# A change to a kernel

A Trainium2 kernel in raw Bass. Each change is traced through the code before it is run; then its result is given, and at the end why.

## The inputs

From the reference program:

~~~python
D_MODEL = 1024
BATCH = 1
SEQ = 256
DEPTH = 2
N_MIXERS = 2
DN_HEADS = 8
DN_HEAD_DIM = 128
DN_DIM = DN_HEADS * DN_HEAD_DIM
DN_CONV = 4
DN_CHUNK = 64
DN_IN = 4 * DN_DIM + 2 * DN_HEADS
MB_HEADS = 8
MB_HEAD_DIM = D_MODEL // MB_HEADS
MB_DIM = MB_HEADS * MB_HEAD_DIM
MB_BLOCK = 256
MB_TOPK = 3
MB_QCHUNK = 16
D_FF = 4 * D_MODEL
RMS_EPS = 1e-6
N_DN_LAYERS = (DEPTH + 1) // 2
N_MB_LAYERS = DEPTH // 2
DEPTH_2 = 1
CHUNK = 64
Q_BLOCK = 128
MEM_LEN = 256
HEAD_DIM = 64
BR_W = 512
N_BRANCH = 4
A_HEADS = BR_W // (2 * HEAD_DIM)
F_HEADS = BR_W // HEAD_DIM
CONV_W = BR_W
CONV_K = 31
SC_W = BR_W
SC_K = 3
IN_COLS = 3 * BR_W + (3 * BR_W + F_HEADS) + 2 * CONV_W + 3 * SC_W
X_HEADS = 4
X_HEAD_DIM = 128
X_W = X_HEADS * X_HEAD_DIM
D_FF_2 = 2816
FFN_K = 3
EPS = 1e-6
_drawn_inputs = setup_inputs
def setup_inputs(seed=0):
    out = dict(first_inputs(seed))
    for name, value in second_inputs(seed + 1).items():
        if name != "x":
            out[name + "_2"] = value
    return out
def setup_inputs(seed=0):
    import zlib
    import numpy as np
    out = dict(_drawn_inputs(seed))
    spreads = {}
    factors = {'dn_out_norm_g': 3.51,
     'b_fgt_2': 33.992,
     'lam_q1_2': 7.963,
     'lam_k1_2': 5.698,
     'lam_k2_2': 5.034,
     'diff_norm_2': 2.888,
     'b_glu_2': 8.0,
     'conv_dw_b_2': 4.078,
     'conv_ln_g_2': 2.929,
     'conv_ln_b_2': 8.0,
     'b_gate_2': 8.0,
     'ffn_dw_b_2': 3.634,
     'mlp_norm_g': 2.805}
    for name, (base, spread) in spreads.items():
        noise = np.random.default_rng([zlib.crc32(name.encode()), seed]).standard_normal(out[name].shape)
        drawn = base * np.exp(spread * noise) if base else spread * noise
        out[name] = __import__('jax').numpy.asarray(drawn.astype(out[name].dtype))
    for name, factor in factors.items():
        out[name] = (out[name] * factor).astype(out[name].dtype)
    return out
~~~

## The kernel

This version passes the check below. Parts that the changes do not touch are left out, as marked.

~~~python
from contextlib import ExitStack
import concourse.bass as bass
from concourse import mybir
F32 = mybir.dt.float32
F32R = mybir.dt.float32r
I32 = mybir.dt.int32
ALU = mybir.AluOpType
ACT = mybir.ActivationFunctionType
AX = mybir.AxisListType.X
P = 128
T = 256
NT = T // P
D = 1024
KT = D // P
# ... lines 15 to 21 left out
    def __init__(self, sem, value, step=0):
        self.sem, self.value, self.step = sem, value, step
# ... lines 24 to 28 left out
        self.sem, self.count = sem, 0
# ... lines 30 to 40 left out
        self.bank, self.n, self.step, self.ps = bank, n, step, bank.ps
        self.filled, self.freed = bank.filled, bank.freed
# ... lines 43 to 47 left out
        self.ps, self.filled, self.freed, self.count = ps, filled, freed, 0
# ... lines 49 to 57 left out
        self.sem, self.n = sem, 0
# ... lines 59 to 66 left out
        self.acc, self.ready, self.parts = acc, ready, parts
        self.uba, self.uss, self.squares, self.on_d, self.y = uba, uss, squares, on_d, y
        self.pe_cum, self.dve_cum, self.uc, self.last = pe_cum, dve_cum, uc, last
        self.pe_turn, self.act_copy, self.ahead, self.rows = pe_turn, act_copy, ahead, rows
class Block:
    def __init__(self, U, use=None, dst=None, tokens=False, scale=1.0, uses=None):
        self.U, self.use, self.dst, self.tokens, self.scale, self.uses = U, use, dst, tokens, scale, uses
# ... lines 74 to 79 left out
        self.parts, self.ready = parts, ready
# ... lines 81 to 85 left out
        self.e, self.diff, self.ready = e, diff, ready
# ... lines 87 to 90 left out
def build(nc, A, out):
    ctx = ExitStack()
    with ctx:
        def sb(name, shape, dt=F32, c=ctx):
# ... lines 95 to 105 stand in the diff
        gain = sb("gain", [P, 2, D])
        smh, sml = (x.rearrange("p a b t -> p (a b t)").rearrange("p (k n) -> p k n", k=KT) for x in (hhi, hlo))
# ... lines 108 to 114 stand in the diff
        masks = sb("masks", [P, 768])
# ... lines 116 to 122 stand in the diff
        dn_x = sb("dn_x", [P, 512])
# ... lines 124 to 131 stand in the diff
            banks.append(Bank(ps, sem(f"filled{b}"), sem(f"freed{b}")))
        G, O = banks[:4], banks[4:]
# ... lines 134 to 151 left out
        mem_in = sem("mem_in")
# ... lines 153 to 157 left out
        d2t = Signal(sem("d2t"))
# ... lines 159 to 166 stand in the diff
        state = {"U": 0}
# ... lines 168 to 187 left out
        def load(sp, U, src, n=0, i=0):
# ... lines 189 to 195 left out
        def split_hi(act, U, n=0, i=0):
            V = U + AHEAD
            if not n and V >= total_units:
                return
            s = V % RING
            r = V % RAW
            act.wait_ge(raw_in[r], 16 * (V // RAW + 1) + (16 * (n // RAW) * i if n else 0))
            if V >= RING:
                act.wait_ge(unit_begun, at_unit(V - RING + 2, n, i))
            nc.scalar.activation(whi[:, s, :], raw[:, r, :], ACT.Copy).then_inc(hi_ready, 1)
        def split_lo(dve, U, n=0, i=0):
            V = U + AHEAD
            if not n and V >= total_units:
                return
            s = V % RING
            dve.wait_ge(hi_ready, at_unit(V + 1, n, i))
            nc.vector.tensor_tensor(wlo[:, s, :], raw[:, V % RAW, :], f32(whi[:, s, :]),
                                    ALU.subtract).then_inc(lo_ready, 1)
# ... lines 214 to 223 left out
        def first_split_lo(dve, half):
# ... lines 225 to 227 left out
                dve.wait_ge(first_hi.sem, first_hi.value)
# ... lines 229 to 234 stand in the diff
                tiles = [(f, k) for f in range(2) for k in range(4 * half, 4 * half + 4)]
# ... lines 236 to 262 left out
        def mm3(pe, o, shi, slo, mhi, mlo, first, last, begins_unit=False):
            ins = pe.matmul(o, shi, mhi, start=first, stop=False, skip_group_check=True)
            if begins_unit:
                ins.then_inc(unit_begun, 1)
            pe.matmul(o, shi, mlo, start=False, stop=False, skip_group_check=True)
            return pe.matmul(o, slo, mhi, start=False, stop=last, skip_group_check=True)
        sm_hi, sm_lo = Signal(sem("sm_hi")), Signal(sem("sm_lo"))
# ... lines 270 to 275 stand in the diff
            ins.then_inc(use.filled, 1)
        def narrow_copy(act, use, n):
            act.wait_ge(use.filled, use.n + 1)
            nc.scalar.activation(head_rows[0:n, 0:T], use.ps[0:n, 0:T], ACT.Copy).then_inc(use.freed, 1)
# ... lines 280 to 306 left out
        def gemm_features(pe, U, use, ahi, alo, n=0, i=0, kts=KT, wk0=0, begins=True, norm=None):
            s = U % RING
            pe.wait_ge(lo_ready, at_unit(U + 1, n, i))
            if use.n:
                pe.wait_ge(use.freed, use.at(i))
            wh, wl = wview(whi, s, KT), wview(wlo, s, KT)
            if norm:
                after_norm_product(pe, use, wh, wl, ahi, alo, norm)
                return
            for f, k in [(f, k) for f in range(2) for k in range(kts)]:
                fs = slice(f * P, (f + 1) * P)
                ins = mm3(pe, use.ps[:, f * T:(f + 1) * T], wh[:, wk0 + k, fs], wl[:, wk0 + k, fs],
                          ahi[:, k, :], alo[:, k, :], f == 0 and k == 0,
                          f == 1 and k == kts - 1, begins and f == 0 and k == 0)
            ins.then_inc(use.filled, 1)
        def wide_sums(use):
            return use.ps[:, :].rearrange("p (x t) -> p x t", x=2)
        def wide_features(pe, U, uses, n=0, i=0, norm=None, between=None):
            s = U % RING
# ... lines 326 to 335 stand in the diff
# ... lines 336 to 365 left out
        def copy_low(act, dst, uses, copied, i=0, f=None):
# ... lines 367 to 375 left out
        def add_low(dve, dst, uses, copied, i=0, f=None):
# ... lines 377 to 380 left out
        def features_part(pe, U, use, ahi, alo, first, last):
            s = U % RING
            if first == 0:
                pe.wait_ge(lo_ready, U + 1)
                if use.n:
                    pe.wait_ge(use.freed, use.n)
            wh, wl = wview(whi, s, KT), wview(wlo, s, KT)
            for n in range(first, last):
                f, k = n // KT, n % KT
                fs = slice(f * P, (f + 1) * P)
                ins = mm3(pe, use.ps[:, f * T:(f + 1) * T], wh[:, k, fs], wl[:, k, fs], ahi[:, k, :], alo[:, k, :],
# ... lines 392 to 398 stand in the diff
                if tok.n:
                    pe.wait_ge(tok.freed, tok.n)
            wh, wl = wview(whi, s, KT), wview(wlo, s, KT)
            o, ts = tok.ps[:, t * T:(t + 1) * T], slice(t * P, (t + 1) * P)
            for half in range(2):
                pe.wait_ge(norm.hi[2 * t + half].sem, norm.hi[2 * t + half].value)
                for k in range(4 * half, 4 * half + 4):
                    ins = pe.matmul(o, xhi[:, k, ts], wh[:, k, :], start=(t == 0 and k == 0), stop=False,
                                    skip_group_check=True)
                    if t == 0 and k == 0:
                        ins.then_inc(unit_begun, 1)
                    pe.matmul(o, xhi[:, k, ts], wl[:, k, :], start=False, stop=False, skip_group_check=True)
            for half in range(2):
                part = norm.parts[2 * t + half]
                pe.wait_ge(part.freed, part.n + 1)
                for k in range(4 * half, 4 * half + 4):
                    ins = pe.matmul(o, xlo[:, k, ts], wh[:, k, :], start=False, stop=(t == 1 and k == KT - 1),
                                    skip_group_check=True)
            if t == 1:
                ins.then_inc(tok.filled, 1)
# ... lines 419 to 439 left out
        def gemm_tokens(pe, U, use, ahi, alo, between=None):
# ... lines 441 to 454 left out
        def gemm_rows(pe, U, uses, ahi, alo, first=False, last=False, n=0, i=0):
# ... lines 456 to 472 left out
        def gemm_rows_by_tile(pe, Us, uses, operands, ready, first=False, between=None, late=None):
            for t in range(NT):
# ... lines 475 to 498 left out
# ... lines 499 to 505 stand in the diff
# ... lines 506 to 539 left out
        x_tile, ba_in, fg_in = [sem("x_in0"), sem("x_in1")], sem("ba_in"), sem("fg_in")
# ... lines 541 to 548 left out
        conv_y = common[:, 5752:5752 + 1024].rearrange("p (f t) -> p f t", f=4)
# ... lines 550 to 564 left out
        def load_gain(pool, g, units=0):
# ... lines 566 to 729 left out
        def act_hand_over(act, norm, last, kv=None):
# ... lines 731 to 741 left out
        def dve_hand_over(dve, add, norm, last, kv=None):
# ... lines 743 to 756 left out
        def pe_hand_over(pe, norm, kv=None, spare=0, ahead=None):
# ... lines 758 to 888 left out
        bm = chains_of(common[:, 6144:8192])
        dk = [common[:, 8192 + 512 * p_:8704 + 512 * p_].rearrange("p (h n) -> p h n", h=4) for p_ in range(2)]
        xt = [v.rearrange("p (h n) -> p h n", h=4) for v in (common[:, 9216:9728], dn_x[:, :])] + dk
        at = [v.rearrange("p (h n) -> p h n", h=4) for v in (extra[:, 6240:6752], extra[:, 6752:7264],
                                                             head_rows[:, :], masks[:, 0:512])]
# ... lines 894 to 903 left out
        HALF_ROWS = [slice(0, 64), slice(64, P)]
# ... lines 905 to 916 left out
        def deltanet_in(norm):
            W = A["dn_w_in"][0]
# ... lines 919 to 952 left out
            def pe_in(pe):
                for u in range(12):
# ... lines 955 to 961 stand in the diff
# ... lines 962 to 1093 left out
        def deltanet_chains(proj):
            B = G + O
# ... lines 1096 to 1142 left out
            def free(pe, use):
                if use.n:
                    pe.wait_ge(use.freed, use.n)
# ... lines 1146 to 1156 left out
            def sub(use, hd, rows):
                return use.ps[rows, 64 * hd:64 * hd + 64]
# ... lines 1159 to 1167 left out
            def turn_blocks(pe, use, src):
                free(pe, use)
                for hd in range(4):
                    for rows in HALF_ROWS:
                        ins = pe.matmul(sub(use, hd, rows), src(hd, rows), ident[rows, rows], start=(hd == 0),
# ... lines 1173 to 1179 stand in the diff
                pe.matmul(uD[c].ps[:, :], lowerk, flat(dgu[c]), start=True, stop=True).then_inc(uD[c].filled, 1)
# ... lines 1181 to 1220 left out
            def pe_levels(pe):
                for s in range(5):
# ... lines 1223 to 1226 left out
                    for c in range(4):
                        pe.wait_ge(lv[s][c][0].freed, lv[s][c][0].n + 1)
                        four_blocks(pe, lv[s][c][1], lambda hd, b, rows: yb_[c][rows, hd, :],
                                    lambda hd, b, rows: xt[c][rows, hd, 0:64])
                for c in range(4):
# ... lines 1232 to 1254 stand in the diff
                    turn_four(pe, uV[g][0], lambda hd: vt_(g, hd, 0))
# ... lines 1256 to 1258 left out
                for g in range(2):
                    pe.wait_ge(lv[5][2 * g][1].freed, lv[5][2 * g][1].n + 1)
# ... lines 1261 to 1302 left out
            def act_keys(act, c):
                g, t = CH[c]
                n = 8 * t + 4 * g
                nc.scalar.activation(key_select[t][:, 4 * g:4 * g + 4, :], row_of[:, n:n + 4].unsqueeze(2).broadcast_to((P, 4, P)),
                                     ACT.Copy).then_inc(keys_spread[c].sem, 1)
            def act_key_rows(act):
                act.wait_ge(uT.filled, uT.n + 1)
                nc.scalar.activation(row_parts[:, 0:P], uT.ps[:, 0:P], ACT.Copy).then_inc(keys_hi.sem, 1)
            def act_ident(act, c):
                act.wait_ge(uG[c].freed, uG[c].n + 1)
                nc.scalar.activation(xt[c][:, :, 0:64], bc3(block_ident, 4), ACT.Copy).then_inc(ident_in[c].sem, 1)
# ... lines 1314 to 1322 stand in the diff
                nc.scalar.activation(xt[c][rows, :, 0:64], bc3(ident[rows, 0:64], 4), ACT.Copy)\
# ... lines 1324 to 1342 left out
            def act_levels(act):
                for s in range(6):
# ... lines 1345 to 1356 left out
# ... lines 1357 to 1363 stand in the diff
                act.wait_ge(use.filled, use.n + 1)
                nc.scalar.activation(flat(dst), use.ps[:, :], ACT.Copy).then_inc(use.freed, 1)
# ... lines 1366 to 1371 left out
            def act_output(act):
# ... lines 1373 to 1383 left out
                for g in range(2):
                    act_copy(act, st[g], uS[g])
# ... lines 1386 to 1391 stand in the diff
                act_output_squares(act, 1, 0)
# ... lines 1393 to 1399 stand in the diff
                        act.wait_ge(uY[g][pr].freed, uY[g][pr].n + 1)
                        nc.scalar.activation(parts[g][pr][0], ytmp(g, pr), ACT.Copy).then_inc(y_hi[g][pr].sem, 1)
# ... lines 1402 to 1404 left out
            def act_f(act):
                act_setup(act)
# ... lines 1407 to 1413 stand in the diff
# ... lines 1414 to 1478 left out
            def dve_levels(dve):
                def turn(s, c):
# ... lines 1481 to 1486 stand in the diff
# ... lines 1487 to 1490 left out
                        else:
                            nc.vector.tensor_copy(xt[c][HALF_ROWS[0], :, HALF_ROWS[1]], packed(use.ps[HALF_ROWS[0]]))\
# ... lines 1493 to 1500 stand in the diff
# ... lines 1501 to 1505 left out
            def dve_output(dve):
# ... lines 1507 to 1509 left out
                for g in range(2):
# ... lines 1511 to 1518 left out
                    for hd in range(4):
# ... lines 1520 to 1525 stand in the diff
                    nc.vector.tensor_tensor(flat(on[g][1]), uO1[g].ps[:, :], flat(qs[g]), ALU.add)\
                        .then_inc(uO1[g].freed, 1)
                for g in range(2):
                    hs = slice(4 * g, 4 * g + 4)
# ... lines 1530 to 1536 stand in the diff
# ... lines 1537 to 1579 left out
        def rows_gemm(W, operands, ready, inner=None):
# ... lines 1581 to 1607 left out
        def two(ap):
# ... lines 1609 to 1615 stand in the diff
                gemm_features(pe, b.U, b.use, ahi, alo, norm=norm)
        def block_copy(act, b):
            act.wait_ge(b.use.filled, b.use.n + 1)
            nc.scalar.activation(b.dst, b.use.ps[:, :], ACT.Copy, scale=b.scale).then_inc(b.use.freed, 1)
# ... lines 1620 to 1892 left out
        def moba(norm, WO):
            W = A["mb_w_in"][0]
# ... lines 1895 to 1902 left out
            for n in range(4):
                qu, ku, vu = (b.use for b in blocks[3 * n:3 * n + 3])
                heads.append(attend(
                    3 * n + 2, qu, ku, vu,
                    q=lambda x, t, n=n: tq(n, x, t),
# ... lines 1908 to 1914 stand in the diff
# ... lines 1915 to 2044 left out
        def block2(norm, gates0):
            W = A["w_in_2"][0]
# ... lines 2047 to 2053 left out
            CONV, SHORT, TRIO, MIX = 0, 4, 10, 22
            LN = MIX + 7
            S = []
# ... lines 2057 to 2076 left out
            def dve_short_conv(dve):
# ... lines 2078 to 2094 left out
                nc.vector.tensor_tensor(sbb, sbb, sy.rearrange("p f t -> p (f t)"), ALU.mult)\
# ... lines 2096 to 2107 stand in the diff
                act.wait_ge(b.use.filled, b.use.n + 1)
# ... lines 2109 to 2167 left out
            for item in order:
# ... lines 2169 to 2175 left out
                if item == 0:
                    for n in range(4):
# ... lines 2178 to 2181 left out
                        heads.append(attend(
# ... lines 2183 to 2185 left out
                            v=lambda x, t, views=views, width=width: views[2][:, t * T + width * x:
# ... lines 2187 to 2195 stand in the diff
                prods[j] += added.many(2)
# ... lines 2197 to 2268 left out
            def act_silu(act):
                act.wait_ge(ur.freed, ur.n + 1)
                for f in range(4):
                    ins = nc.scalar.activation(conv_y[:, f, :], conv_y[:, f, :], ACT.Silu,
# ... lines 2273 to 2282 stand in the diff
            def act_gate(act, e):
# ... lines 2284 to 2314 left out
            def pe_f(pe):
                for e, b in enumerate(S):
# ... lines 2317 to 2320 left out
                    elif e in branch_at:
                        j, half = branch_at[e]
                        for c in BRANCHES[half]:
                            n = 2 * half + c
# ... lines 2325 to 2331 stand in the diff
                        block_product(pe, b, norm=None if e else norm,
# ... lines 2333 to 2428 left out
            def pool_f(pool):
# ... lines 2430 to 2438 left out
# ... lines 2439 to 2445 stand in the diff
                block_product(pe, b, *xm)
            def act_f(act):
                act.wait_ge(b.use.filled, b.use.n + 1)
                dst = xk[:, 2 * j:2 * j + 2, :] if j < 2 else xv[:, :, 256 * (j - 2):256 * (j - 1)]
                nc.scalar.activation(dst, two(b.use.ps[:, :]), ACT.Copy).then_inc(b.use.freed, 1)
            return Part(pe=pe_f, act=act_f, last=b.use, y=b.U)
        def cross_attention(norm, kv):
            W = A["w_xq_2"][0]
# ... lines 2454 to 2458 left out
            a = attend(1, blocks[1].use, blocks[0].use, kv.last,
# ... lines 2460 to 2474 stand in the diff
# ... lines 2475 to 2488 left out
            def dve_f(dve):
# ... lines 2490 to 2495 left out
# ... lines 2496 to 2502 stand in the diff
# ... lines 2503 to 2613 left out
            def z_part(ap, f):
                return ap[:, f * T:(f + 1) * T]
            def pe_last(pe):
# ... lines 2617 to 2620 left out
                for f in range(2):
                    if z_uses[f].n:
# ... lines 2623 to 2630 stand in the diff
                act_block(act, z, 0)
                for f in range(2):
                    act.wait_ge(z_uses[f].filled, z_uses[f].n + 1)
# ... lines 2634 to 2655 left out
            def dve_last(dve):
# ... lines 2657 to 2659 left out
# ... lines 2660 to 2671 stand in the diff
                gemm_rows(pe, d0, acc, hhi[:, 0], hlo[:, 0], first=True)
# ... lines 2673 to 2794 left out
        mem_tiles = [qkv[:, f:f + 4, :].rearrange("p f t -> p (f t)") for f in (0, 16)]
# ... lines 2796 to 2836 stand in the diff
        block = ctx.enter_context(nc.Block())
        @block.sync
        def _(sp):
            x_r = A["x"][0].rearrange("(t p) n -> p t n", p=P)
            for t in range(NT):
                sp.dma_start(h[:, t, :], x_r[:, t, :]).then_inc(x_tile[t], 16)
# ... lines 2843 to 3069 left out
~~~

## The check

Each version is built for the chip and then run in the instruction-level simulator with its race detector on. The run must end, and the outputs must be finite and agree with the reference within bounds. A version can fail by a data race, a semaphore race, a deadlock, NaN or inf, wrong values, a read of memory that it has not written, or a refusal by the build. The simulator fills memory that was never written with NaN and refuses most reads of bytes that still belong to an earlier tile. The race detector takes semaphore waits and drains, with what follows from them, as order. Queue order serves between TensorE's matmuls and transposes, except in the row-tile case below; on another engine it does not order a compute instruction's write after an earlier compute instruction's read, whatever the distance. It also counts as data races, when nothing orders them, two engines on one PSUM bank and 32-partition quadrant, reads included; two matmuls from different row tiles of one tiling mode into one bank and quadrant; and two Pool instructions in which different Q7 cores both read or both write the same 16 partitions, the cores being counted from each operand's start partition. A wait on an engine's compute instruction covers its earlier compute instructions. Most reads of SBUF or PSUM bytes last written under another tensor's name are refused, padding included.

## Change 1, to the kernel above

~~~diff
--- before.py
+++ after.py
@@ -95,11 +95,17 @@
             return c.enter_context(nc.sbuf_tensor(name, shape, dt))
         def sem(name):
             return ctx.enter_context(nc.semaphore(name))
+        def f32(ap):
+            return ap.bitcast(F32)
         raw = sb("raw", [P, RAW, UNIT])
         whi = sb("whi", [P, RING, UNIT], F32R)
         wlo = sb("wlo", [P, RING, UNIT], F32R)
-        xparts = sb("xparts", [P, 2, KT, T], F32R)
-        xhi, xlo = xparts[:, 0], xparts[:, 1]
+        x_flat = sb("xparts", [P, 2 * KT * T + 16], F32R)
+        smo, mhalf, row_of = sb("smo", [P, 64]), sb("mhalf", [P, 32]), sb("row_of", [P, 16])
+        def x_views(at):
+            pair = x_flat[:, at:at + 2 * KT * T].rearrange("p (x k t) -> p x k t", x=2, k=KT)
+            return pair[:, 0], pair[:, 1], pair
+        x_wide, x_narrow = x_views(0), x_views(8)
         hhi = sb("hhi", [P, 2, 2, T], F32R)
         hlo = sb("hlo", [P, 2, 2, T], F32R)
         h = sb("h", [P, NT, D])
@@ -108,7 +114,6 @@
         smr = sb("smr", [P, KT, 16])
         ident = sb("ident", [P, P])
         ones = sb("ones", [P, P])
-        row_of = sb("row_of", [P, 16])
         staged_rows = sb("staged_rows", [P, 2, P])
         row_parts = sb("row_parts", [P, 2 * P], F32R)
         upper = sb("upper", [P, P])
@@ -116,7 +121,6 @@
         amask = masks[:, 0:384]
         fmask = masks[:, 384:768]
         dn_lower = sb("dn_lower", [P, P])
-        smo = sb("smo", [P, 64])
         sm = sb("sm", [P, 256])
         common = sb("common", [P, 9848])
         head_rows = sb("head_rows", [P, 512])
@@ -124,8 +128,12 @@
         dn_ctx = ExitStack()
         with dn_ctx:
             extra = sb("dn_extra", [P, 8192], F32, dn_ctx)
-        bhi = sb("bhi", [P, 16, T], F32R)
-        blo = sb("blo", [P, 16, T], F32R)
+        B_STEP = 16 * T + P
+        b_flat = sb("branches", [P, 2 * B_STEP - P + 16], F32R)
+        def b_views(at, n):
+            return [b_flat[:, at + B_STEP * part:at + B_STEP * part + n * T].rearrange("p (f t) -> p f t", f=n)
+                    for part in range(2)]
+        b_rows, b_moving = b_views(8, 8), b_views(16, 16)
         banks = []
         for b in range(8):
             ps = ctx.enter_context(nc.psum_tensor(f"bank{b}", [P, 512], F32))
@@ -159,8 +167,6 @@
         a2t = Signal(sem("a2t"))
         p2t = Signal(sem("p2t"))
         out_done = sem("out_done")
-        def f32(ap):
-            return ap.bitcast(F32)
         def bc3(ap, n):
             return ap.unsqueeze(1).broadcast_to((ap.shape[0], n, ap.shape[1]))
         stream = []
@@ -229,6 +235,7 @@
             nc.vector.tensor_tensor(wlo[:, 0, FIRST[half]], raw[:, 0, FIRST[half]], f32(whi[:, 0, FIRST[half]]),
                                     ALU.subtract).then_inc(lo_ready if half else first_lo.sem, 1)
         def first_product(pe, use, norm):
+            xhi, xlo, _ = x_narrow
             wh, wl = wview(whi, 0, KT), wview(wlo, 0, KT)
             pe.wait_ge(use.freed, use.n)
             for half in range(2):
@@ -270,6 +277,7 @@
         narrow_padded = sem("narrow_padded")
         tables_built = sem("tables_built")
         def narrow_product(pe, use):
+            xhi, xlo, _ = x_narrow
             for k in range(KT):
                 ins = mm3(pe, use.ps[:, 0:T], smh[:, k, :], sml[:, k, :], xhi[:, k, :], xlo[:, k, :], k == 0,
                           k == KT - 1)
@@ -326,10 +334,10 @@
             pe.wait_ge(lo_ready, at_unit(U + 1, n, i))
             wh, wl = wview(whi, s, KT), wview(wlo, s, KT)
             def low_weights(f, k, start):
-                return pe.matmul(uses[f].ps[:, 0:T], wl[:, k, f * P:(f + 1) * P], xhi[:, k, :], start=start, stop=False,
-                                 skip_group_check=True)
+                return pe.matmul(uses[f].ps[:, 0:T], wl[:, k, f * P:(f + 1) * P], x_wide[0][:, k, :], start=start,
+                                 stop=False, skip_group_check=True)
             def high_weights(f, k, stop):
-                return pe.matmul(wide_sums(uses[f]), wh[:, k, f * P:(f + 1) * P], xparts[:, :, k, :], start=False,
+                return pe.matmul(wide_sums(uses[f]), wh[:, k, f * P:(f + 1) * P], x_wide[2][:, :, k, :], start=False,
                                  stop=stop, skip_group_check=True)
             if norm:
                 for half in range(2):
@@ -392,7 +400,8 @@
                           n == 0, n == 2 * KT - 1, n == 0)
             if last == 2 * KT:
                 ins.then_inc(use.filled, 1)
-        def tile_product(pe, U, tok, norm, t):
+        def tile_product(pe, U, tok, norm, t, view):
+            xhi, xlo, _ = view
             s = U % RING
             if t == 0:
                 pe.wait_ge(lo_ready, U + 1)
@@ -499,7 +508,6 @@
                 if between and t == 0:
                     between(pe)
         nss, nms, nrs = sb("nss", [P, 48]), sb("nms", [P, 24]), sb("nrs", [P, 24])
-        mhalf = sb("mhalf", [P, 32])
         groups = [
             [A["dn_conv_w"][0].rearrange("j (k p) -> (j k) p", p=P), A["b_gate_2"][0].rearrange("(k p) -> k p", p=P)],
             [A["ffn_dw_2"][0].rearrange("j (k p) -> (j k) p", p=P)[0:128, :]],
@@ -955,7 +963,7 @@
                     if u == 0:
                         first_product(pe, uses[0], norm)
                     else:
-                        gemm_features(pe, units[u], uses[u], xhi, xlo)
+                        gemm_features(pe, units[u], uses[u], *x_narrow[:2])
                     if u == 0:
                         constants.pe(pe)
                         pe.wait_ge(sm_lo.sem, sm_lo.value)
@@ -1173,7 +1181,7 @@
                                         stop=(hd == 3), skip_group_check=True)
                 ins.then_inc(use.filled, 1)
             def pe_z(pe, j, a, b):
-                features_part(pe, z[j].U, z[j].use, xhi, xlo, a, b)
+                features_part(pe, z[j].U, z[j].use, *x_narrow[:2], a, b)
             def pe_decays(pe, c):
                 pe.wait_ge(gates_spread[c].sem, gates_spread[c].value)
                 free(pe, uD[c])
@@ -1232,23 +1240,37 @@
                     pe.wait_ge(lv[4][c][1].freed, lv[4][c][1].n + 1)
                     turn_blocks(pe, lv[4][c][2], lambda hd, rows: xt[c][rows, hd, 0:64])
                 first, second = HALF_ROWS
-                for c in range(4):
-                    use = lv[5][c][0]
+                def upper_ready(c):
                     pe.wait_ge(lv[4][c][2].freed, lv[4][c][2].n + 1)
-                    free(pe, use)
-                    for hd in range(4):
-                        ins = pe.matmul(sub(use, hd, second), bm[c][first, hd, second], xi_[c][first, hd, :],
-                                        start=(hd == 0), stop=(hd == 3), skip_group_check=True)
-                    ins.then_inc(use.filled, 1)
-                for c in range(4):
-                    use = lv[5][c][1]
+                    free(pe, lv[5][c][0])
+                def upper_block(c, hd):
+                    ins = pe.matmul(sub(lv[5][c][0], hd, second), bm[c][first, hd, second], xi_[c][first, hd, :],
+                                    start=(hd == 0), stop=(hd == 3), skip_group_check=True)
+                    if hd == 3:
+                        ins.then_inc(lv[5][c][0].filled, 1)
+                def lower_ready(c):
                     pe.wait_ge(lv[5][c][0].freed, lv[5][c][0].n + 1)
                     pe.wait_ge(moved[c].sem, moved[c].value)
-                    free(pe, use)
+                    free(pe, lv[5][c][1])
+                def lower_block(c, hd):
+                    ins = pe.matmul(sub(lv[5][c][1], hd, first), yb_[c][second, hd, :], xt[c][second, hd, second],
+                                    start=(hd == 0), stop=(hd == 3), skip_group_check=True)
+                    if hd == 3:
+                        ins.then_inc(lv[5][c][1].filled, 1)
+                for c in range(2):
+                    upper_ready(c)
                     for hd in range(4):
-                        ins = pe.matmul(sub(use, hd, first), yb_[c][second, hd, :], xt[c][second, hd, second],
-                                        start=(hd == 0), stop=(hd == 3), skip_group_check=True)
-                    ins.then_inc(use.filled, 1)
+                        upper_block(c, hd)
+                for c in range(2):
+                    upper_ready(c + 2)
+                    lower_ready(c)
+                    for hd in range(4):
+                        upper_block(c + 2, hd)
+                        lower_block(c, hd)
+                for c in range(2, 4):
+                    lower_ready(c)
+                    for hd in range(4):
+                        lower_block(c, hd)
             def pe_output(pe):
                 for g in range(2):
                     turn_four(pe, uK[g], lambda hd: kt_(g, hd, 0))
@@ -1314,9 +1336,6 @@
             def act_turned(act, c, use):
                 act.wait_ge(use.filled, use.n + 1)
                 nc.scalar.activation(flat(xi_[c]), use.ps[:, 0:256], ACT.Copy).then_inc(use.freed, 1)
-            def act_move_block(act, c):
-                rows = HALF_ROWS[1]
-                nc.scalar.activation(xt[c][rows, :, rows], xt[c][rows, :, 0:64], ACT.Copy).then_inc(moved[c].sem, 1)
             def act_clear_block(act, c):
                 rows = HALF_ROWS[1]
                 act.wait_ge(moved[c].sem, moved[c].value)
@@ -1357,7 +1376,6 @@
                     if s == 4:
                         for c in range(4):
                             act_turned(act, c, lv[s][c][2])
-                            act_move_block(act, c)
                 for c in range(4):
                     act_clear_block(act, c)
             def act_copy(act, dst, use):
@@ -1386,6 +1404,7 @@
                     act_copy(act, on[g][0], uO0[g])
                 act.wait_ge(uO0[0].freed, uO0[0].n + 1)
                 act_output_squares(act, 0, 0)
+                split_hi(act, z[2].U)
                 for g in range(2):
                     act_copy(act, uu[g][1], uU1[g])
                 act.wait_ge(uO0[1].freed, uO0[1].n + 1)
@@ -1393,7 +1412,6 @@
                 for g in range(2):
                     act.wait_ge(uO1[g].freed, uO1[g].n + 1)
                     act_output_squares(act, g, 1).then_inc(o_ss[g].sem, 1)
-                split_hi(act, z[2].U)
                 act_z(act, z[2], 2, ACT.Silu)
                 for g in range(2):
                     for pr in range(2):
@@ -1407,7 +1425,7 @@
                 act_levels(act)
                 act_output(act)
             parts = [[(hhi[:, pr], hlo[:, pr]) for pr in range(2)],
-                     [(xhi[:, 2 * pr:2 * pr + 2, :], xlo[:, 2 * pr:2 * pr + 2, :]) for pr in range(2)]]
+                     [tuple(x_[:, 2 * pr:2 * pr + 2, :] for x_ in x_wide[:2]) for pr in range(2)]]
             def ytmp(g, pr):
                 return yt[g][:, 512 * pr:512 * pr + 512].rearrange("p (f t) -> p f t", f=2)
             def link(dve, ins):
@@ -1481,6 +1499,10 @@
                     use = lv[s][c][1]
                     dve.wait_ge(use.freed, use.n + 1)
                     dve_turn(dve, s + 1, c)
+                def move_block(c):
+                    rows = HALF_ROWS[1]
+                    dve.wait_ge(lv[4][c][1].freed, lv[4][c][1].n + 1)
+                    nc.vector.tensor_copy(xt[c][rows, :, rows], xt[c][rows, :, 0:64]).then_inc(moved[c].sem, 1)
                 for s in range(6):
                     for c in range(4):
                         use = lv[s][c][1]
@@ -1493,8 +1515,12 @@
                                 .then_inc(use.freed, 1)
                         if s < 4 and c:
                             turn(s, c - 1)
+                        elif s == 4 and c:
+                            move_block(c - 1)
                     if s < 4:
                         turn(s, 3)
+                    elif s == 4:
+                        move_block(3)
                     if s < 2:
                         split_lo(dve, z[s].U)
             def dve_values(dve, g, t):
@@ -1520,6 +1546,7 @@
                         n = 4 * g + hd
                         ins = nc.vector.tensor_scalar(qs[g][:, hd, :], blk(uQS[g], hd), egc[:, 1, n:n + 1], None, ALU.mult)
                     ins.then_inc(uQS[g].freed, 1)
+                split_lo(dve, z[2].U)
                 for g in range(2):
                     dve.wait_ge(uQS[g].freed, uQS[g].n + 1)
                     dve.wait_ge(uO1[g].filled, uO1[g].n + 1)
@@ -1530,7 +1557,6 @@
                     dve.wait_ge(o_ss[g].sem, o_ss[g].value)
                     nc.vector.tensor_scalar(fo[:, :, hs], sso[:, :, hs], 1.0 / 128, EPS, ALU.mult, ALU.add)\
                         .then_inc(o_ms[g].sem, 1)
-                split_lo(dve, z[2].U)
                 for g in range(2):
                     hs = slice(4 * g, 4 * g + 4)
                     dve.wait_ge(o_rt[g].sem, o_rt[g].value)
@@ -1609,7 +1635,7 @@
             return ap.rearrange("p (f t) -> p f t", f=2)
         def block_of(W, c0, bank, dst=None, tokens=False, scale=1.0, row=0):
             return Block(U=unit(features(W, c0, row)), use=bank.use(), dst=dst, tokens=tokens, scale=scale)
-        def block_product(pe, b, ahi=xhi, alo=xlo, norm=None, between=None):
+        def block_product(pe, b, ahi=x_narrow[0], alo=x_narrow[1], norm=None, between=None):
             if b.tokens:
                 gemm_tokens(pe, b.U, b.use, ahi, alo, between)
             else:
@@ -1908,7 +1934,7 @@
                     k=lambda x, w, n=n: two(trio_views(n)[1])[:, x, 0:w],
                     v=lambda x, t, n=n: trio_views(n)[2][:, t * T + x * P:t * T + (x + 1) * P],
                     n_lane=2, kind="whole", slopes=lambda x, n=n: 2.0 ** -(2 * n + x + 1),
-                    ydst=lambda part, x, n=n: (bhi, blo)[part][:, 2 * n + x, :], vbanks=[G[2], G[3]],
+                    ydst=lambda part, x, n=n: b_rows[part][:, 2 * n + x, :], vbanks=[G[2], G[3]],
                     lbuf=lanes, banks=G if n == 3 else O))
             acc = [b.use() for b in O]
             ready = [a.ready for a in heads]
@@ -2096,12 +2122,12 @@
                     .then_inc(ys_d.sem, 1)
             def act_short_hi(act):
                 act.wait_ge(ys_d.sem, ys_d.value)
-                nc.scalar.activation(bhi[:, 12:16, :].rearrange("p f t -> p (f t)"), sbb, ACT.Copy)\
+                nc.scalar.activation(b_moving[0][:, 12:16, :].rearrange("p f t -> p (f t)"), sbb, ACT.Copy)\
                     .then_inc(ys_h.sem, 1)
             def dve_short_lo(dve):
                 dve.wait_ge(ys_h.sem, ys_h.value)
-                nc.vector.tensor_tensor(blo[:, 12:16, :].rearrange("p f t -> p (f t)"), sbb,
-                                        f32(bhi[:, 12:16, :].rearrange("p f t -> p (f t)")),
+                nc.vector.tensor_tensor(b_moving[1][:, 12:16, :].rearrange("p f t -> p (f t)"), sbb,
+                                        f32(b_moving[0][:, 12:16, :].rearrange("p f t -> p (f t)")),
                                         ALU.subtract).then_inc(ys_lo.sem, 1)
             def act_glu(act, j):
                 b = S[CONV + j]
@@ -2187,9 +2213,9 @@
                                                                               t * T + width * (x + 1)],
                             n_lane=4, kind="diff" if diff else "half", vbanks=[G[2], G[3]], lbuf=lanes,
                             extra_scores=None if diff else (lambda pe, o, x, t, m=m: gate_scores(pe, o, x, t, m)),
-                            ydst=(lambda part, _, n=n: (bhi, blo)[part][:, 2 * n:2 * n + 2, :].rearrange(
+                            ydst=(lambda part, _, n=n: b_moving[part][:, 2 * n:2 * n + 2, :].rearrange(
                                 "p f t -> p (f t)")) if diff else
-                            (lambda part, p_, m=m: (bhi, blo)[part][:, 4 + 2 * m + p_, :])))
+                            (lambda part, p_, m=m: b_moving[part][:, 4 + 2 * m + p_, :])))
                 branch_at[len(S)] = (item, 0)
                 S.append(Block(U=unit(features(WB, 256 * item)), uses=[G[2].use(), bank().use()]))
             for j in range(4):
@@ -2273,10 +2299,10 @@
                                                scale=ln_g[:, f:f + 1], bias=ln_b[:, f:f + 1])
                 ins.then_inc(act_self.sem, act_self.add(1))
                 act.wait_ge(act_self.sem, act_self.n)
-                nc.scalar.activation(bhi[:, 8:12, :], conv_y, ACT.Copy).then_inc(s_a.sem, 1)
+                nc.scalar.activation(b_moving[0][:, 8:12, :], conv_y, ACT.Copy).then_inc(s_a.sem, 1)
             def dve_lo(dve):
                 dve.wait_ge(s_a.sem, s_a.value)
-                nc.vector.tensor_tensor(blo[:, 8:12, :], conv_y, f32(bhi[:, 8:12, :]), ALU.subtract)\
+                nc.vector.tensor_tensor(b_moving[1][:, 8:12, :], conv_y, f32(b_moving[0][:, 8:12, :]), ALU.subtract)\
                     .then_inc(y_lo.sem, 1)
             branch_ready = [heads[0].ready + heads[1].ready, heads[2].ready + heads[3].ready,
                             [y_lo.done], [ys_lo.done]]
@@ -2325,7 +2351,7 @@
                             if j == 0:
                                 for sem_, value in branch_ready[n]:
                                     pe.wait_ge(sem_, value)
-                            gemm_features(pe, b.U, b.uses[c], bhi[:, 4 * n:4 * n + 4, :], blo[:, 4 * n:4 * n + 4, :],
+                            gemm_features(pe, b.U, b.uses[c], b_moving[0][:, 4 * n:4 * n + 4, :], b_moving[1][:, 4 * n:4 * n + 4, :],
                                           kts=4, wk0=4 * c, begins=(c == BRANCHES[half][0]))
                     else:
                         late = [a for a in heads if a.diff and e == a.e + 3]
@@ -2439,7 +2465,7 @@
                 pool_root(pool)
             return Part(pe=pe_f, act=act_f, dve=dve_f, pool=pool_f, acc=acc, last=last_rows[1])
         def memory_block(j, norm):
-            xm = bhi[:, 8:16, :], blo[:, 8:16, :]
+            xm = [b_[:, 8:16, :] for b_ in b_moving]
             b = block_of(A["w_xkv_2"][0], 256 * j, O[j % 2], tokens=j >= 2)
             def pe_f(pe):
                 wait_parts(pe, norm)
@@ -2460,15 +2486,15 @@
                        q=lambda x, t: qv[:, x, t * P:(t + 1) * P], k=lambda x, w: xk[:, x, :],
                        v=lambda x, t: xv[:, t, x * P:(x + 1) * P], n_lane=4, kind="whole", full=True,
                        vbanks=[G[2], G[3]], lbuf=pb, scale=128.0 ** -0.5,
-                       ydst=lambda part, p_: (bhi, blo)[part][:, 2 * p_:2 * p_ + 2, :].rearrange(
+                       ydst=lambda part, p_: b_rows[part][:, 2 * p_:2 * p_ + 2, :].rearrange(
                            "p f t -> p (f t)"))
             def pe_f(pe):
-                tile_product(pe, blocks[0].U, tok, norm, 1)
-                features_part(pe, blocks[1].U, blocks[1].use, xhi, xlo, 0, 4)
+                tile_product(pe, blocks[0].U, tok, norm, 1, x_narrow)
+                features_part(pe, blocks[1].U, blocks[1].use, *x_narrow[:2], 0, 4)
                 turn_tokens(pe, tok, blocks[0].use)
-                features_part(pe, blocks[1].U, blocks[1].use, xhi, xlo, 4, 8)
+                features_part(pe, blocks[1].U, blocks[1].use, *x_narrow[:2], 4, 8)
                 a.scores(pe, FIRST_LANES)
-                features_part(pe, blocks[1].U, blocks[1].use, xhi, xlo, 8, 16)
+                features_part(pe, blocks[1].U, blocks[1].use, *x_narrow[:2], 8, 16)
                 a.turn(pe, FIRST_LANES)
                 a.scores(pe, LAST_LANES)
                 a.values(pe, FIRST_LANES)
@@ -2496,7 +2522,7 @@
                 split_lo(dve, blocks[1].U)
                 a.y_lo(dve, [1])
             def pe_ahead(pe):
-                tile_product(pe, blocks[0].U, tok, norm, 0)
+                tile_product(pe, blocks[0].U, tok, norm, 0, x_narrow)
             return Part(pe=pe_f, act=act_f, dve=dve_f, ready=[[r] for r in a.ready], ahead=pe_ahead)
         def conv_mlp(norm):
             W, WD = A["w_up_2"][0], A["w_down_2"][0]
@@ -2623,8 +2649,8 @@
                         pe.wait_ge(z_uses[f].freed, z_uses[f].n)
                     fs = slice(f * P, (f + 1) * P)
                     for k in range(KT):
-                        ins = mm3(pe, z_part(z_uses[f].ps, f), wh[:, k, fs], wl[:, k, fs], xhi[:, k, :], xlo[:, k, :],
-                                  k == 0, k == KT - 1, f == 0 and k == 0)
+                        ins = mm3(pe, z_part(z_uses[f].ps, f), wh[:, k, fs], wl[:, k, fs], x_wide[0][:, k, :],
+                                  x_wide[1][:, k, :], k == 0, k == KT - 1, f == 0 and k == 0)
                     ins.then_inc(z_uses[f].filled, 1)
             def act_last(act):
                 act_half(act, z, 0, 0)
@@ -2660,12 +2686,12 @@
                 dve_last_lo(dve, 0)
                 dve_last_lo(dve, 1)
             def pe_ahead(pe):
-                tile_product(pe, b0.us[0], tok, norm, 0)
+                tile_product(pe, b0.us[0], tok, norm, 0, x_wide)
             def pe_block(pe, b, i=0):
                 for half in range(2):
                     wide_features(pe, b.us[half], b.uses[half], b.n, i)
             def pe_f(pe):
-                tile_product(pe, b0.us[0], tok, norm, 1)
+                tile_product(pe, b0.us[0], tok, norm, 1, x_wide)
                 wide_features(pe, b0.us[1], b0.uses[1], between=lambda pe: turn_tokens_apart(pe, tok, b0.uses[0]))
                 pe_block(pe, b1)
                 pe.wait_ge(b0.lo.sem, b0.lo.value)
@@ -2796,41 +2822,42 @@
         sm1, sm_lo = sm_hi.next(), Signal(sem("narrow_lo_1")).next()
         sm2, sm_lo2 = sm_hi.next(), Signal(sem("narrow_lo_2")).next()
         def pairs(n):
-            return [(bhi[:, 2 * k:2 * k + 2, :], blo[:, 2 * k:2 * k + 2, :]) for k in range(n)]
+            return [tuple(b_[:, 2 * k:2 * k + 2, :] for b_ in b_rows) for k in range(n)]
         constants = turned_constants()
         ba_weights = narrow(16, ba_in, sm1, sm_lo)
-        norm_dn = transposed_norm([h[:, t, :] for t in range(NT)], A["mix_norm_g"][0:1], lambda t, k: (x_tile[t], 16), xhi, xlo,
+        norm_dn = transposed_norm([h[:, t, :] for t in range(NT)], A["mix_norm_g"][0:1], lambda t, k: (x_tile[t], 16),
+                                  *x_narrow[:2],
                                   spread=[O[k].ps[:, :] for k in range(2)])
         proj_dn = deltanet_in(norm_dn)
         chains_dn = deltanet_chains(proj_dn)
-        norm_mem = transposed_norm(mem_tiles, A["norm_mem_2"], lambda t, k: (mem_in, 16 * NT), bhi[:, 8:16, :],
-                                   blo[:, 8:16, :])
+        norm_mem = transposed_norm(mem_tiles, A["norm_mem_2"], lambda t, k: (mem_in, 16 * NT),
+                                   *[b_[:, 8:16, :] for b_ in b_moving])
         out_dn = rows_gemm(A["dn_w_out"][0], chains_dn.parts,
                            [[chains_dn.y[k // 2][k % 2].done] for k in range(4)], norm_mem)
         kv0 = memory_block(0, norm_mem)
         add_dn = add_rows(out_dn.acc)
-        norm_mlp0 = transposed_norm([h[:, t, :] for t in range(NT)], A["mlp_norm_g"][0:1], add_dn.ready, xhi, xlo)
+        norm_mlp0 = transposed_norm([h[:, t, :] for t in range(NT)], A["mlp_norm_g"][0:1], add_dn.ready, *x_wide[:2])
         mlp0 = mlp(A["mlp_w_up"][0], A["mlp_w_down"][0], norm_mlp0)
         add_mlp0 = add_rows(mlp0.acc)
         kv1 = memory_block(1, norm_mem)
-        norm_mb = transposed_norm([h[:, t, :] for t in range(NT)], A["mix_norm_g"][1:2], add_mlp0.ready, xhi, xlo)
+        norm_mb = transposed_norm([h[:, t, :] for t in range(NT)], A["mix_norm_g"][1:2], add_mlp0.ready, *x_narrow[:2])
         block1 = moba(norm_mb, A["mb_w_out"][0])
         add_mb = add_rows(block1.acc)
-        norm_mlp1 = transposed_norm([h[:, t, :] for t in range(NT)], A["mlp_norm_g"][1:2], add_mb.ready, xhi, xlo)
+        norm_mlp1 = transposed_norm([h[:, t, :] for t in range(NT)], A["mlp_norm_g"][1:2], add_mb.ready, *x_wide[:2])
         mlp1 = mlp(A["mlp_w_up"][1], A["mlp_w_down"][1], norm_mlp1)
         add_mlp1 = add_rows(mlp1.acc)
         kv2, kv3 = memory_block(2, norm_mem), memory_block(3, norm_mem)
         norm_final = norm_in_place(add_mlp1.ready, A["final_norm_g"].rearrange("(a n) -> a n", a=1))
-        norm_mix = transposed_norm([h[:, t, :] for t in range(NT)], A["norm_mix_pre_2"], norm_final.ready, xhi, xlo)
+        norm_mix = transposed_norm([h[:, t, :] for t in range(NT)], A["norm_mix_pre_2"], norm_final.ready, *x_narrow[:2])
         fg_weights = narrow(8, fg_in, sm2, sm_lo2)
         gates = forget_gates(norm_mix)
         mix = block2(norm_mix, gates)
         add_mix = add_normed_rows(mix.acc, A["norm_mix_post_2"])
-        norm_cross = transposed_norm([h[:, t, :] for t in range(NT)], A["norm_x_pre_2"], add_mix.ready, xhi, xlo)
+        norm_cross = transposed_norm([h[:, t, :] for t in range(NT)], A["norm_x_pre_2"], add_mix.ready, *x_narrow[:2])
         cross = cross_attention(norm_cross, kv3)
         out_cross = rows_gemm(A["w_xo_2"][0], pairs(2), cross.ready)
         add_cross = add_normed_rows(out_cross.acc, A["norm_x_post_2"])
-        norm_ffn = transposed_norm([h[:, t, :] for t in range(NT)], A["norm_ffn_pre_2"], add_cross.ready, xhi, xlo)
+        norm_ffn = transposed_norm([h[:, t, :] for t in range(NT)], A["norm_ffn_pre_2"], add_cross.ready, *x_wide[:2])
         ffn = conv_mlp(norm_ffn)
         out_rows = add_normed_rows(ffn.acc, A["norm_ffn_post_2"])
         total_units = state["U"]
~~~

### Trace

1. Hunks in order.
 - `f32` moves up. `xparts` becomes `x_flat` [P, 4112] with views at columns 0 (`x_wide`) and 8 (`x_narrow`). `smo`, `mhalf`, `row_of` are allocated earlier.
 - `bhi`/`blo` become `b_flat` "branches", with `b_rows` at 8 (8 features) and `b_moving` at 16 (16 features), `B_STEP` 4224.
 - The products `first_product`, `narrow_product`, `wide_features`, `tile_product`, `pe_in`, `pe_z` name a view.
 - `pe_levels` interleaves the upper blocks of chain c+2 with the lower blocks of chain c.
 - The block move goes from ACT (`act_move_block`) to DVE (`move_block`).
 - `split_hi(act, z[2].U)` and `split_lo(dve, z[2].U)` come earlier.
 - `parts`, MoBA, `block2`, memory blocks, cross attention, conv MLP and the norms name a view.

2. Do the new views stay in bounds? `x_narrow` covers 8..4104 and `x_wide` 0..4096, inside 4112. `b_flat` has 2*4224-128+16 = 8336 columns. `b_moving` part 1 is 16+4224 = 4240 to 4240+4096 = 8336, exactly the end. `b_rows` part 1 is 4232 to 6280. The starts are 32 or 64 bytes into a 4-byte dtype, so the element-alignment rule in the Trainium skill's SBUF page holds. Growth is 16+144 columns, 640 bytes per partition; the total cannot be formed from the printed lines.

3. Does each reader use its writer's view?
 - `norm_dn`: writer `*x_narrow[:2]`; readers `first_product`, `narrow_product`, `pe_in`, `pe_z`, all narrow.
 - `norm_mlp0`, `norm_mlp1`, `norm_ffn`: writer wide; readers `wide_features`, `tile_product(..., x_wide)`, `pe_last`, all wide.
 - `norm_mb`, `norm_mix`, `norm_cross`: narrow; readers `block_product` with defaults `x_narrow[0]`, `x_narrow[1]`, `narrow_product`, `features_part`, and `tile_product(..., x_narrow)`.
 - `norm_mem`: `b_[:, 8:16, :]` of `b_moving`; `xm` is the same slice.
 - MoBA and cross `ydst`: `b_rows`; `pairs(n)` reads `b_rows`.
 - `block2`: writers and the branch product all use `b_moving`.
 No mismatch is printed.

4. The views overlap askew: narrow hi k=7 is 1800..2056 and wide lo k=0 starts at 2048. Can a new-view write meet an old-view read that the old layout kept apart? Tile-wise products are the place to look: `gemm_rows_by_tile` reads tile t=1 last, but the next norm's writes to the view wait for its transposes (`uses[q].filled`), which PE issues behind that product. After `out_dn` the operands are `parts[1]` in `x_wide`, and `norm_mlp0` writes `x_wide`; token columns 0..127 and 128..255 of each feature stay apart. For the other view changes, the products before the norm are the MLP's down-projections, MoBA's output on `b_rows`, and `out_cross` on `b_rows`. Their x reads lie upstream of the data that the norm waits on. This closes.

5. `parts[1]` writes (`x_wide`, hi 0..1024, lo 2048..3072) against `pe_z` reads of all of `x_narrow`: every feature of x is read by each z unit, so the writes to features 0..3 already had to follow the last z product. The 8-column skew only adds feature 7 of hi, which the same product reads. The ordering lines are left out, but no new dependence arises.

6. Memory norm kept across MoBA: `b_moving` features 8..15 of part 0 are 2064..4112, and `b_rows` part 0 is 8..2056. Part 1: 6288..8336 against 4232..6280. Disjoint by 8 columns on both sides, so kv1 to kv3 still read the norm's bytes.

7. `b_flat` comes after `dn_extra` is released, so it may lie on those bytes. The norm then writes 2064..4112 and 6288..8336 where it wrote 2048..4096 and 6144..8192. Is a live DeltaNet value at extra columns 4096..4111? The users of those columns are left out. The printed users, `at` at 6240..7264, belong to the DeltaNet chains, well before `norm_mem`, the inner part of `out_dn`. The columns are the last tokens of the norm's last feature, written late. Nothing printed makes this a fault.

8. PE order is now U0 U1, (U2,L0), (U3,L1), L2, L3. `lower_ready(0)` waits for `lv[5][0][0].freed`. ACT's level 5 comes after four `act_turned`, whose `lv[4][c][2]` fills PE issued before U0. No PE instruction that those need lies behind L0, so this pair makes no cycle. A bank shared by L0 and U3 could reverse the use order, but the allocation lines are left out; with 8 banks for 4 chains nothing shows such sharing.

9. Row tiles: U reads rows 0..63 and writes partitions 64..127; L reads rows 64..127 and writes 0..63. The Trainium skill's PSUM page puts the collision at bank × quadrant. The interleaved matmuls write disjoint quadrants even if a bank were common. `start=(hd == 0)` clears only the quadrants written, so the groups do not disturb each other's bits.

10. `move_block(c)` on DVE waits for `lv[4][c][1].freed`, n+1, the increment of the level-4 evacuation. At s=4, c=1 moves chain 0, c=3 moves chain 2, then `move_block(3)`. The write of `xt[c][rows, :, 64:128]` therefore has its source landed. Earlier DVE readers of those bytes (`dk` for c=2, 3) are covered, since a wait on an engine's compute instruction covers its earlier compute instructions. PE waits for `moved[c]` before L. `act_clear_block` waits for `moved[c]` too, and ACT has passed `lv[4][c][2].filled`, so the turn's read of columns 0..63 is over. Both operands start at partition 64. One increment replaces one.

11. z[2] splits: can the earlier `split_hi` stall? It waits for `raw_in` and for `unit_begun` of unit V-RING+1, with `uU1` copies now behind it. If PE began that unit only after consuming `uu[g][1]`, there would be a cycle. RING, AHEAD and the `pe_output` lines are left out. On DVE, `split_lo` needs `hi_ready`; ACT reaches it after `uS`, `uO0` and one square, none of which needs the later DVE `uO1` add. The visible part is acyclic. The slot's WAR is carried by ACT's `unit_begun` wait into `hi_ready`.

12. Forecast: the riskiest printed access is DVE's new write of the moved block, closed by the `lv[4][c][1].freed` wait and by `moved[c]` at both consumers. The residual doubts are the unseen place of unit starts around `split_hi(z[2])` (a hang) and unseen bank allocation. No printed line fails, so a pass is the likelier end.

Verdict before the run: it passes the check (chance of passing: 77 in 100).

### Result

The version passed the check. It also gave the right result on a Trainium2 chip.

## Why change 1 passed

A near version was refused by the build:

~~~text
AssertionError: ran out of SBUF while allocating tensor dn_extra (dt.float32[128, 8192]); need 32768B, have 4288B (base=225056, top=229344)
  line 3076, in kernel: build(nc, aps, out)
  line 133, in build: extra = sb("dn_extra", [P, 8192], F32, dn_ctx)
  line 95, in sb: return c.enter_context(nc.sbuf_tensor(name, shape, dt))
~~~

From that version to this one (the hunks that bear on the fault; 13 others are left out):

~~~diff
--- before.py
+++ after.py
@@ -96,16 +96,15 @@
         def sem(name):
             return ctx.enter_context(nc.semaphore(name))
+        def f32(ap):
+            return ap.bitcast(F32)
         raw = sb("raw", [P, RAW, UNIT])
         whi = sb("whi", [P, RING, UNIT], F32R)
         wlo = sb("wlo", [P, RING, UNIT], F32R)
-        x_flat = sb("xparts", [P, 2 * KT * T + 32], F32R)
-        b_flat = [sb(n_, [P, 16 * T + 32], F32R) for n_ in ("bhi", "blo")]
+        x_flat = sb("xparts", [P, 2 * KT * T + 16], F32R)
+        smo, mhalf, row_of = sb("smo", [P, 64]), sb("mhalf", [P, 32]), sb("row_of", [P, 16])
         def x_views(at):
             pair = x_flat[:, at:at + 2 * KT * T].rearrange("p (x k t) -> p x k t", x=2, k=KT)
             return pair[:, 0], pair[:, 1], pair
-        def b_views(at):
-            return [b_[:, at:at + 16 * T].rearrange("p (f t) -> p f t", f=16) for b_ in b_flat]
         x_wide, x_narrow = x_views(0), x_views(8)
-        b_rows, b_moving = b_views(0), b_views(8)
         hhi = sb("hhi", [P, 2, 2, T], F32R)
         hlo = sb("hlo", [P, 2, 2, T], F32R)
@@ -132,4 +129,10 @@
         with dn_ctx:
             extra = sb("dn_extra", [P, 8192], F32, dn_ctx)
+        B_STEP = 16 * T + P
+        b_flat = sb("branches", [P, 2 * B_STEP - P + 16], F32R)
+        def b_views(at, n):
+            return [b_flat[:, at + B_STEP * part:at + B_STEP * part + n * T].rearrange("p (f t) -> p f t", f=n)
+                    for part in range(2)]
+        b_rows, b_moving = b_views(8, 8), b_views(16, 16)
         banks = []
         for b in range(8):
~~~

The change could most easily have broken on SBUF space. In this version `b_flat = sb("branches", [P, 2 * B_STEP - P + 16], F32R)` stands after the `with dn_ctx:` block that allocates `dn_extra`. When that block ends its bytes are released, so the two tensors share one range.

The near version held the same branch storage as `b_flat = [sb(n_, [P, 16 * T + 32], F32R) for n_ in ("bhi", "blo")]`, above `extra = sb("dn_extra", [P, 8192], F32, dn_ctx)`. That is 2 × 4128 × 4 = 33024 bytes per partition, live while `dn_extra` is allocated. The message gives base 225056 and top 229344, so 4288 bytes were left for 32768. Taking the 33024 bytes away puts the base near 192032, with 37312 free: 32768 fits, and so does `branches` at 8336 × 4 = 33344 in its turn.

The deciding rule, that allocation fails when live tensors exceed the space, comes from the message; the release on leaving the context comes from the code and the Bass description of `sbuf_tensor`. Thirteen other hunks between the two versions are not shown. The near version's build stopped first, so it says nothing about the block move to DVE, the interleaved level 5 or the earlier z splits; their safety rests on this version's pass.

The trace in hindsight. Recounted: 4112 and 8336 columns, `b_rows` part 1 at 4232 to 6280, and 640 bytes of growth all hold.

Step 7 came nearest to the cause: it states that `b_flat` follows the release of `dn_extra`, but uses this only to ask about live values. Step 2 left the sum open as "the total cannot be formed", and the last step named the DVE block move as riskiest, so the space risk was not weighed.

Steps 5, 7, 8 and 11 rested partly on left-out lines: the order after `pe_z`, the users of the overlaid columns, the bank allocation and the place of the unit starts. The pass settles these doubts for the simulator, and the right result on the chip was reported as well.

To carry over. When a change re-cuts a buffer that shares space with a tensor held in a scoped context, check that its allocation still comes after that context closes, and add up the bytes live at the scoped allocation.
